# Overflow passes of the expert loop split into an up-projection half and a down-projection half, with earlier release of the w1 and w3 ring slots

A Trainium2 kernel in raw Bass, reviewed for correctness before it was run.

## The reference

~~~python
import math
import jax, jax.numpy as jnp
from jax import lax
import numpy as np
D_MODEL = 1024
BATCH = 1
SEQ = 256
DEPTH = 4
N_MIXERS = 3
N_LAYERS_A = (DEPTH + 2) // 3
N_LAYERS_B = (DEPTH + 1) // 3
N_LAYERS_C = DEPTH // 3
A_HEADS = 8
A_DK = 128
A_DV = 128
A_QK_W = A_HEADS * A_DK
A_V_W = A_HEADS * A_DV
A_CONV = 4
A_CHUNK = 64
A_IN_W = 2 * A_QK_W + 2 * A_V_W + 2 * A_HEADS
B_DH = 64
B_HEADS = D_MODEL // (2 * B_DH)
B_BLOCK = 128
REL_BUCKETS = 32
REL_MAX_DIST = 128
C_CHUNK = 128
C_HALF = 2 * D_MODEL
C_GROUPS = 8
C_GW = C_HALF // C_GROUPS
N_EXPERTS = 16
N_GROUPS = 4
EXPERTS_PER_GROUP = N_EXPERTS // N_GROUPS
TOP_K = 2
D_EXPERT = 512
DN_ALPHA = (2 * DEPTH) ** 0.25
DN_BETA = (8 * DEPTH) ** -0.25
EPS = 1e-5
kernel_name = "hybrid_deltanet_diffattn_gmlp_groupmoe"
def layer_norm(x, g, b):
    xf = x.astype(jnp.float32)
    mu = jnp.mean(xf, -1, keepdims=True)
    var = jnp.mean(jnp.square(xf - mu), -1, keepdims=True)
    return ((xf - mu) * lax.rsqrt(var + EPS) * g + b).astype(x.dtype)
def rms_norm(x, g):
    xf = x.astype(jnp.float32)
    return (xf * lax.rsqrt(jnp.mean(xf * xf, -1, keepdims=True) + EPS) * g).astype(x.dtype)
def l2norm(x):
    xf = x.astype(jnp.float32)
    return xf * lax.rsqrt(jnp.sum(xf * xf, -1, keepdims=True) + 1e-6)
def causal_short_conv(x, w):
    kw = w.shape[0]
    s = x.shape[1]
    xp = jnp.pad(x, ((0, 0), (kw - 1, 0), (0, 0)))
    y = xp[:, 0:s] * w[0]
    for j in range(1, kw):
        y = y + xp[:, j:j + s] * w[j]
    return y
def gated_delta_rule(q, k, v, g, beta):
    b, s, h, dk = q.shape
    dv = v.shape[-1]
    c = A_CHUNK
    n = s // c
    f32 = jnp.float32
    def to_chunks(t):
        t = t.astype(f32).reshape((b, n, c, h) + t.shape[3:])
        return jnp.moveaxis(t, 3, 1)
    q = to_chunks(q) * dk ** -0.5
    k = to_chunks(k)
    v = to_chunks(v)
    beta = to_chunks(beta)
    g = jnp.cumsum(to_chunks(g), axis=-1)
    idx = jnp.arange(c)
    causal = idx[:, None] >= idx[None, :]
    strict = idx[:, None] > idx[None, :]
    decay = jnp.exp(jnp.where(causal, g[..., :, None] - g[..., None, :], -jnp.inf))
    kb = k * beta[..., None]
    a_mat = jnp.where(strict, jnp.einsum('bhncd,bhnmd->bhncm', kb, k) * decay, 0.0)
    rhs = jnp.concatenate([v * beta[..., None], kb * jnp.exp(g)[..., None]], axis=-1)
    sol = lax.linalg.triangular_solve(a_mat + jnp.eye(c, dtype=f32), rhs,
                                      left_side=True, lower=True, unit_diagonal=True)
    u, w = sol[..., :dv], sol[..., dv:]
    attn = jnp.einsum('bhncd,bhnmd->bhncm', q, k) * decay
    q_dec = q * jnp.exp(g)[..., None]
    g_last = g[..., -1]
    k_dec = k * jnp.exp(g_last[..., None] - g)[..., None]
    def step(state, xs):
        attn_c, qd, kd, u_c, w_c, gl = xs
        v_new = u_c - jnp.einsum('bhck,bhkv->bhcv', w_c, state)
        o = jnp.einsum('bhck,bhkv->bhcv', qd, state) + jnp.einsum('bhcm,bhmv->bhcv', attn_c, v_new)
        state = state * jnp.exp(gl)[..., None, None] + jnp.einsum('bhck,bhcv->bhkv', kd, v_new)
        return state, o
    xs = tuple(jnp.moveaxis(t, 2, 0) for t in (attn, q_dec, k_dec, u, w, g_last))
    s0 = jnp.zeros((b, h, dk, dv), f32)
    _, o = lax.scan(step, s0, xs)
    return jnp.transpose(o, (1, 0, 3, 2, 4)).reshape(b, s, h, dv)
def gated_deltanet_mixer(x, w_in, conv_w, a_log, dt_bias, norm_g, w_out):
    b, s, _ = x.shape
    proj = x @ w_in
    qkv, gate, a_raw, b_raw = jnp.split(
        proj, [2 * A_QK_W + A_V_W, 2 * A_QK_W + 2 * A_V_W, 2 * A_QK_W + 2 * A_V_W + A_HEADS], axis=-1)
    qkv = jax.nn.silu(causal_short_conv(qkv, conv_w))
    q, k, v = jnp.split(qkv, [A_QK_W, 2 * A_QK_W], axis=-1)
    q = l2norm(q.reshape(b, s, A_HEADS, A_DK))
    k = l2norm(k.reshape(b, s, A_HEADS, A_DK))
    v = v.reshape(b, s, A_HEADS, A_DV)
    g = -jnp.exp(a_log.astype(jnp.float32)) * jax.nn.softplus(a_raw.astype(jnp.float32) + dt_bias)
    beta = jax.nn.sigmoid(b_raw.astype(jnp.float32))
    o = gated_delta_rule(q, k, v, g, beta)
    o = rms_norm(o, norm_g) * jax.nn.silu(gate.reshape(b, s, A_HEADS, A_DV).astype(jnp.float32))
    return o.reshape(b, s, A_V_W).astype(x.dtype) @ w_out
def rel_position_bucket(rel):
    n = jnp.maximum(rel, 0)
    max_exact = REL_BUCKETS // 2
    large = max_exact + (jnp.log(jnp.maximum(n, 1).astype(jnp.float32) / max_exact)
                         / math.log(REL_MAX_DIST / max_exact) * (REL_BUCKETS - max_exact)).astype(jnp.int32)
    large = jnp.minimum(large, REL_BUCKETS - 1)
    return jnp.where(n < max_exact, n, large)
def diff_attention_mixer(x, w_in, lam, norm_g, w_out, rel_bias, lambda_init):
    b, s, _ = x.shape
    q, k, v = jnp.split(x @ w_in, 3, axis=-1)
    q = q.reshape(b, s, B_HEADS, 2, B_DH)
    k = k.reshape(b, s, B_HEADS, 2, B_DH)
    v = v.reshape(b, s, B_HEADS, 2 * B_DH)
    lamf = lam.astype(jnp.float32)
    lam_full = jnp.exp(jnp.sum(lamf[0] * lamf[1])) - jnp.exp(jnp.sum(lamf[2] * lamf[3])) + lambda_init
    nblk = s // B_BLOCK
    qb = jnp.moveaxis(q.reshape(b, nblk, B_BLOCK, B_HEADS, 2, B_DH), 1, 0)
    kpos = jnp.arange(s)
    def block(args):
        qi, q_blk = args
        qpos = qi * B_BLOCK + jnp.arange(B_BLOCK)
        rel = qpos[:, None] - kpos[None, :]
        bias = rel_bias.astype(jnp.float32)[rel_position_bucket(rel)]
        logits = (jnp.einsum('bqhmd,bkhmd->bhmqk', q_blk, k).astype(jnp.float32) * B_DH ** -0.5
                  + jnp.transpose(bias, (2, 0, 1))[None, :, None])
        logits = jnp.where(rel >= 0, logits, -jnp.inf)
        p = jax.nn.softmax(logits, axis=-1)
        attn = p[:, :, 0] - lam_full * p[:, :, 1]
        return jnp.einsum('bhqk,bkhd->bqhd', attn.astype(v.dtype), v)
    o = lax.map(block, (jnp.arange(nblk), qb))
    o = jnp.moveaxis(o, 0, 1).reshape(b, s, B_HEADS, 2 * B_DH)
    o = rms_norm(o, norm_g) * (1.0 - lambda_init)
    return o.reshape(b, s, D_MODEL).astype(x.dtype) @ w_out
def chunked_gmlp_mixer(x, w_in, ln_g, ln_b, w_s, b_s, w_out):
    b, s, _ = x.shape
    z = jax.nn.gelu(x @ w_in, approximate=False)
    u, v = jnp.split(z, 2, axis=-1)
    v = layer_norm(v, ln_g, ln_b)
    n = s // C_CHUNK
    v = v.reshape(b, n, C_CHUNK, C_GROUPS, C_GW)
    idx = jnp.arange(C_CHUNK)
    w_causal = jnp.where(idx[:, None] >= idx[None, :], w_s, 0.0)
    mixed = jnp.einsum('gts,bnsgc->bntgc', w_causal, v) + jnp.transpose(b_s)[:, :, None]
    return (u * mixed.reshape(b, s, C_HALF)) @ w_out
def grouped_moe(x, w_router, router_bias, w1, w3, w2):
    b, s, d = x.shape
    t = x.reshape(b * s, d)
    scores = jax.nn.sigmoid((t @ w_router).astype(jnp.float32))
    sel = scores + router_bias.astype(jnp.float32)
    grp_score = jnp.sum(lax.top_k(sel.reshape(-1, N_GROUPS, EXPERTS_PER_GROUP), TOP_K)[0], -1)
    best = jnp.argmax(grp_score, -1)
    in_group = (jnp.arange(N_EXPERTS) // EXPERTS_PER_GROUP)[None, :] == best[:, None]
    _, top_idx = lax.top_k(jnp.where(in_group, sel, -jnp.inf), TOP_K)
    top_w = jnp.take_along_axis(scores, top_idx, -1)
    top_w = top_w / jnp.sum(top_w, -1, keepdims=True)
    gates = jnp.einsum('tk,tke->te', top_w, jax.nn.one_hot(top_idx, N_EXPERTS, dtype=jnp.float32))
    out = jnp.zeros_like(t)
    for e in range(N_EXPERTS):
        h = jax.nn.silu(t @ w1[e]) * (t @ w3[e])
        out = out + gates[:, e:e + 1].astype(t.dtype) * (h @ w2[e])
    return out.reshape(b, s, d)
def setup_inputs(seed: int = 0) -> dict:
    key = jax.random.key(seed)
    ks = iter(jax.random.split(key, 40))
    f32 = jnp.float32
    def nrm(shape, scale):
        return jax.random.normal(next(ks), shape, f32) * scale
    def gain(shape):
        return 1.0 + nrm(shape, 0.02)
    nA, nB, nC = N_LAYERS_A, N_LAYERS_B, N_LAYERS_C
    a_decay = jax.random.uniform(next(ks), (nA, A_HEADS), f32, 1.0, 16.0)
    dt = jnp.exp(jax.random.uniform(next(ks), (nA, A_HEADS), f32, math.log(1e-3), math.log(1e-1)))
    return {
        "x": nrm((BATCH, SEQ, D_MODEL), 1.0),
        "ln_mix_g": gain((DEPTH, D_MODEL)),
        "ln_mix_b": nrm((DEPTH, D_MODEL), 0.02),
        "ln_ffn_g": gain((DEPTH, D_MODEL)),
        "ln_ffn_b": nrm((DEPTH, D_MODEL), 0.02),
        "a_w_in": nrm((nA, D_MODEL, A_IN_W), D_MODEL ** -0.5),
        "a_conv": nrm((nA, A_CONV, 2 * A_QK_W + A_V_W), A_CONV ** -0.5),
        "a_a_log": jnp.log(a_decay),
        "a_dt_bias": dt + jnp.log(-jnp.expm1(-dt)),
        "a_norm_g": gain((nA, A_DV)),
        "a_w_out": nrm((nA, A_V_W, D_MODEL), A_V_W ** -0.5 * DN_BETA),
        "b_w_in": nrm((nB, D_MODEL, 3 * D_MODEL), D_MODEL ** -0.5),
        "b_lambda": nrm((nB, 4, B_DH), 0.1),
        "b_norm_g": gain((nB, 2 * B_DH)),
        "b_w_out": nrm((nB, D_MODEL, D_MODEL), D_MODEL ** -0.5 * DN_BETA),
        "rel_bias": nrm((REL_BUCKETS, B_HEADS), 0.2),
        "c_w_in": nrm((nC, D_MODEL, 2 * C_HALF), D_MODEL ** -0.5),
        "c_ln_g": gain((nC, C_HALF)),
        "c_ln_b": nrm((nC, C_HALF), 0.02),
        "c_w_s": nrm((nC, C_GROUPS, C_CHUNK, C_CHUNK), C_CHUNK ** -0.5),
        "c_b_s": gain((nC, C_GROUPS, C_CHUNK)),
        "c_w_out": nrm((nC, C_HALF, D_MODEL), C_HALF ** -0.5 * DN_BETA),
        "w_router": nrm((D_MODEL, N_EXPERTS), D_MODEL ** -0.5),
        "router_bias": nrm((N_EXPERTS,), 0.01),
        "e_w1": nrm((DEPTH, N_EXPERTS, D_MODEL, D_EXPERT), D_MODEL ** -0.5),
        "e_w3": nrm((DEPTH, N_EXPERTS, D_MODEL, D_EXPERT), D_MODEL ** -0.5),
        "e_w2": nrm((DEPTH, N_EXPERTS, D_EXPERT, D_MODEL), D_EXPERT ** -0.5 * DN_BETA),
    }
def reference(x, ln_mix_g, ln_mix_b, ln_ffn_g, ln_ffn_b,
              a_w_in, a_conv, a_a_log, a_dt_bias, a_norm_g, a_w_out,
              b_w_in, b_lambda, b_norm_g, b_w_out, rel_bias,
              c_w_in, c_ln_g, c_ln_b, c_w_s, c_b_s, c_w_out,
              w_router, router_bias, e_w1, e_w3, e_w2):
    h = x
    for i in range(DEPTH):
        kind, j = i % N_MIXERS, i // N_MIXERS
        if kind == 0:
            y = gated_deltanet_mixer(h, a_w_in[j], a_conv[j], a_a_log[j], a_dt_bias[j],
                                     a_norm_g[j], a_w_out[j])
        elif kind == 1:
            lambda_init = 0.8 - 0.6 * math.exp(-0.3 * i)
            y = diff_attention_mixer(h, b_w_in[j], b_lambda[j], b_norm_g[j], b_w_out[j],
                                     rel_bias, lambda_init)
        else:
            y = chunked_gmlp_mixer(h, c_w_in[j], c_ln_g[j], c_ln_b[j], c_w_s[j], c_b_s[j], c_w_out[j])
        h = layer_norm(DN_ALPHA * h + y, ln_mix_g[i], ln_mix_b[i])
        m = grouped_moe(h, w_router, router_bias, e_w1[i], e_w3[i], e_w2[i])
        h = layer_norm(DN_ALPHA * h + m, ln_ffn_g[i], ln_ffn_b[i])
    return h
_drawn_inputs = setup_inputs
def setup_inputs(seed=0):
    import zlib
    import numpy as np
    out = dict(_drawn_inputs(seed))
    spreads = {}
    factors = {'a_norm_g': 2.977, 'b_norm_g': 3.091, 'c_ln_g': 21.365, 'c_ln_b': 46.419, 'c_b_s': 14.085}
    for name, (base, spread) in spreads.items():
        noise = np.random.default_rng([zlib.crc32(name.encode()), seed]).standard_normal(out[name].shape)
        drawn = base * np.exp(spread * noise) if base else spread * noise
        out[name] = __import__('jax').numpy.asarray(drawn.astype(out[name].dtype))
    for name, factor in factors.items():
        out[name] = (out[name] * factor).astype(out[name].dtype)
    return out
~~~

## The kernel before

This version passed the check below.

Parts that the change does not touch are left out, as marked.

~~~python
import math
from contextlib import ExitStack
import concourse.bass as bass
from concourse import mybir
F32 = mybir.dt.float32
ACT = mybir.ActivationFunctionType
ALU = mybir.AluOpType
AX = mybir.AxisListType.X
P = 128
D = 1024
SEQ = 256
TT = SEQ // P
KC = D // P
DEPTH = 4
HEADS = 8
CHUNK = 64
E = 16
GROUPS = 4
DE = 512
SLOTS = 6
UNIT = 4096
ALPHA = float((2 * DEPTH) ** 0.25)
EPS = 1e-5
L2EPS = 1e-6
BIG = 1e30
LEVELS = 6
CAP = 64
PASSES = SEQ // CAP
STEPS = 13
PAIR_TURNS = (1, 1, 4, 2, 1, 1, 1, 1)
REL_BUCKETS = 32
TOEP = 384
C_ID, C_NEG, C_LV, C_CUM, C_BLK, C_TRI, C_CD = 0, 128, 256, 1024, 1152, 1280, 1408
C_IOTA = C_CD + E
C_SB = C_IOTA + 2 * CAP
C_OH = C_SB
C_FLIP = C_OH + TOEP
C_ALL = C_FLIP + P
ALL_KINDS = tuple(i % 3 for i in range(DEPTH))
class Turns:
    def __init__(self):
        self.count = [0] * 8
        self.at = {}
    def take(self, bank, *key):
        self.at[key] = (bank, self.count[bank])
        self.count[bank] += 1
    def loop(self, key, per_pass, passes):
        self.at[key] = list(self.count)
        self.count = [c + n * passes for c, n in zip(self.count, per_pass)]
def plan(kinds, with_moe, w):
    turns, units = Turns(), []
# ... lines 52 to 64 left out
    for i, kind in enumerate(kinds):
        j = kinds[:i].count(kind)
        if kind == 0:
            win = w["a_w_in"][j]
# ... lines 69 to 165 left out
def trunk(nc, w, out, kinds=ALL_KINDS, with_moe=True):
    at, units = plan(kinds, with_moe, w)
    n_layers = len(kinds)
    with ExitStack() as ctx:
        def sb(name, shape):
            return ctx.enter_context(nc.sbuf_tensor(name, shape, F32))
        def sem(name):
            return ctx.enter_context(nc.semaphore(name))
        ring = [sb(f"ring{s}", [P, 8, 512]) for s in range(SLOTS)]
        H = sb("H", [P, TT, D])
        HT = sb("HT", [P, KC, SEQ])
        gB = sb("gB", [P, D])
        bB = sb("bB", [P, D])
        K_ = sb("consts_sb", [P, C_SB])
# ... lines 180 to 207 left out
        rs = sb("rs", [P, 4, TT])
        gates = sb("gates", [P, TT, E])
        place = sb("place", [P, TT, PASSES * (E + 2)])
        counts = ctx.enter_context(nc.sbuf_tensor("counts", [1, E], mybir.dt.int32))
        abr = sb("abr", [P, 8, TT, HEADS])
# ... lines 213 to 216 left out
        sm = sb("sm", [P, HEADS, 8])
        def view(lo, a, b):
            return work[:, lo:lo + a * b].rearrange("p (a b) -> p a b", a=a)
        qT, kT, vT = view(0, HEADS, SEQ), view(2048, HEADS, SEQ), view(4096, HEADS, SEQ)
        gate = view(6144, TT, D)
        Ktok, Vtok = view(8192, HEADS, P), view(9216, HEADS, P)
        AT, attnT = view(10240, HEADS, P), view(11264, HEADS, P)
        T, Ti = view(12288, HEADS, P), view(13312, HEADS, P)
        Y, S = view(14336, HEADS, P), view(15360, HEADS, P)
        AM, DT = view(16384, HEADS, P), view(17408, HEADS, P)
        NWT, kd, kG, vnew, EGB = T, Y, AM, DT, Y
        cv = [work[:, 12288 + 256 * n:12544 + 256 * n] for n in range(4)]
        sq = [work[:, 13312 + 512 * n:13824 + 512 * n] for n in range(2)]
        lnr = [work[:, 14336 + 512 * n:14848 + 512 * n] for n in range(2)]
        O = vT
        OT = kT
        TB = work[:, 8192:8192 + HEADS * TOEP].rearrange("p (h k) -> p h k", h=HEADS)
        TBr = work[:, 15360:18432]
        flip = work[:, 11264:11392]
        L = [work[:, 11264 + 768 * n:11264 + 768 * n + 768].rearrange("p (m k) -> p m k", m=2) for n in range(2)]
        PA = [work[:, 12800 + 384 * n:12800 + 384 * n + 384] for n in range(2)]
        PT = [work[:, 13568 + 384 * n:13568 + 384 * n + 384] for n in range(2)]
        bO = view(14336, HEADS, SEQ)
        Vb = view(6144, TT, D)
        bOT = view(4096, HEADS, SEQ)
        u_ = view(0, TT, 2048)
        v_ = view(4096, TT, 2048)
        gC, bC = work[:, 8192:10240], work[:, 10240:12288]
        ws = view(12288, HEADS, P)
        wsT = view(13312, HEADS, P)
        uT = view(4096, 16, SEQ)
        iota2 = K_[:, C_IOTA:C_IOTA + 2 * CAP]
        XH = view(0, TT, D)
        rt = view(8192, 8, TT * E)
        rg = view(8448, 8, TT * GROUPS)
        sel, selg, selgT = view(2048, TT, 2 * CAP), view(2304, TT, 2 * CAP), work[:, 2560:2816]
        x_ = view(2816, KC, 2 * CAP)
        sil, h_, hT = work[:, 3840:4352], work[:, 4352:4864], view(4864, 4, CAP)
        y_ = work[:, 5120:6144]
        m_sel, m_selg = view(6144, TT, CAP), view(6272, TT, 2 * CAP)
        m_x = view(6528, KC, CAP)
        m_sil, m_h, m_turned, m_y = [work[:, 8704 + 512 * n:9216 + 512 * n] for n in range(4)]
        bank = [ctx.enter_context(nc.psum_tensor(f"bank{b}", [P, 512], F32)) for b in range(8)]
        filled = [sem(f"filled{b}") for b in range(8)]
        drained = [sem(f"drained{b}") for b in range(8)]
        slot_in = [sem(f"slot_in{s}") for s in range(SLOTS)]
        params_in = sem("params_in")
        cols_ready = sem("cols_ready")
        masks_in = sem("masks_in")
        x_ready = sem("x_ready")
        rows_in = sem("rows_in")
        rel_out = sem("rel_out")
        toep_in = sem("toep_in")
        cpar_in = sem("cpar_in")
        consts_set = sem("consts_set")
        var_ready = sem("var_ready")
        rstd_ready = sem("rstd_ready")
# ... lines 274 to 329 left out
        def wait_data(eng, *key):
            b, n = at[key]
            eng.wait_ge(filled[b], n + 1)
            return bank[b]
        def wait_copy(eng, *key):
            b, n = at[key]
            eng.wait_ge(drained[b], n + 1)
        def emptied(ins, *key):
            ins.then_inc(drained[at[key][0]], 1)
        scratch = nc.dram_tensor("toeplitz_rows", [HEADS, TOEP], F32, kind="Internal").ap()
        lnp = {1: ("ln_mix_g", "ln_mix_b"), 0: ("ln_ffn_g", "ln_ffn_b")}
        block = ctx.enter_context(nc.Block())
        @block.sync
        def _(sp):
            def load(s, src):
                sp.dma_start(ring[s][:, :, :] if len(src.shape) == 3 and src.shape[1] == 8
                             else ring[s][:, :, :].rearrange("p a b -> p (a b)").rearrange("p (m n) -> p m n", m=4), src).then_inc(slot_in[s], 16)
            def expert_src(i, e, part):
                if part == 2:
                    return w["e_w2"][i, e].rearrange("(m p) n -> p m n", p=P)
                return w["e_w1" if part == 0 else "e_w3"][i, e].rearrange("(k p) n -> p k n", p=P)
            def release(last, back=0):
                if last[0] == "moe":
                    _, i, j, part = last
                    sp.wait_ge(filled[3], at[("moe", i)][3] + E - 2 + j + 1)
                else:
                    b, n = at[last]
                    sp.wait_ge(filled[b], n + 1)
            n = 0
            held = []
            for src, last in units:
                if n == 1:
                    sp.wait_ge(params_in, N_PARAMS)
                if isinstance(src, str):
                    i = last
                    for j in range(2):
                        for part in range(3):
                            if n >= SLOTS:
                                release(held[n - SLOTS])
                            load(n % SLOTS, expert_src(i, j, part))
                            held.append(("moe", i, j, part))
                            n += 1
                    first = at[("moe", i)]
                    with sp.Fori(1, E // 2) as it:
                        for j in range(2):
                            for part in range(3):
                                sp.wait_ge(filled[3], it * 2 + (first[3] - 2 + j + 1))
                                load((n + 3 * j + part) % SLOTS, expert_src(i, it * 2 + j, part))
                    held += [("moe", i, j, part) for _ in range(E // 2 - 1) for j in range(2) for part in range(3)]
                    n += 6 * (E // 2 - 1)
                    continue
                if n >= SLOTS:
                    release(held[n - SLOTS])
                load(n % SLOTS, src)
                held.append(last)
                n += 1
            for tt in range(TT):
                sp.wait_ge(h_ready, 2 * (2 * n_layers - (0 if with_moe else n_layers)) + tt + 1)
                sp.dma_start(out[0, tt * P:(tt + 1) * P, :], H[:, tt, :]).then_inc(out_done, 16)
            sp.wait_ge(out_done, 16 * TT)
        phases = []
        for i in range(n_layers):
# ... lines 392 to 395 left out
        def bcast(src, n):
            return bass.AP(tensor=src.tensor, offset=src.offset, ap=[[0, P], [1, n]])
        @block.gpsimd
        def _(pool):
# ... lines 400 to 407 left out
            for tt in range(TT):
                pool.tensor_scalar(H[:, tt, :], H[:, tt, :], ALPHA, None, ALU.mult).then_inc(h_ready, 1)
            ph = 0
            def residual(phase, which, i):
                nonlocal ph
                g, b = lnp[which]
                if ph:
                    own.wait()
                else:
                    wait_data(pool, "cols")
                    pool.wait_ge(rel_out, 16)
# ... lines 419 to 422 left out
                if phase == last_phase:
                    return
                src = XH if which else H
                if src is H:
                    for k in range(KC):
# ... lines 428 to 436 left out
                for tt in range(TT):
                    pool.tensor_scalar(H[:, tt, :], H[:, tt, :], ALPHA, None, ALU.mult).then_inc(h_ready, 1)
            def delta(i, j):
                for n in range(8):
# ... lines 441 to 464 left out
        def _(act):
# ... lines 466 to 515 left out
            def delta(i, j):
# ... lines 517 to 523 left out
                def silu(c):
                    wait_copy(act, "conv", i, c)
                    dst = (qT, kT)[c // 8][:, c % 8, :]
                    a(dst, cv[c % 4], ACT.Silu).then_inc(silu_qkv, 1)
                def tap(c):
                    ps = wait_data(act, "conv", i, c)
# ... lines 530 to 554 left out
                for n in range(2):
                    a(vT[:, 4 * n:4 * n + 4, :], vT[:, 4 * n:4 * n + 4, :], ACT.Silu).then_inc(silu_qkv, 1)
                for nh in range(2):
                    for tt in range(TT):
                        wait_copy(act, "gate", i, tt, nh)
                a(gate[:, :, :], gate[:, :, :], ACT.Silu).then_inc(gate_silu, 1)
                act.wait_ge(gcol_ready, j + 1)
                own.then(a(gsc[:, 4, :, :], gsc[:, 0, :, :], ACT.Exp))
# ... lines 563 to 605 left out
            def attention(i, j):
# ... lines 607 to 613 left out
                for lo, n, off in ((0, P, P), (P, SEQ, 0)):
                    act.dma_start(TBr.rearrange("p (h k) -> p h k", h=HEADS)[:, :, lo:lo + n],
                                  bass.AP(tensor=scratch.tensor, offset=off, ap=[[1, P], [TOEP, HEADS], [1, n]])).then_inc(toep_in, 16)
                for c in range(16):
                    ps = wait_data(act, "qkT", i, c)
                    emptied(a((qT, kT)[c // 8][:, c % 8, :], ps[:, 0:SEQ], ACT.Copy, scale=0.125 if c < 8 else 1.0), "qkT", i, c)
                for nh in range(2):
                    for tt in range(TT):
# ... lines 622 to 637 left out
            def gmlp(i, j):
# ... lines 639 to 643 left out
                for u in (4, 5, 6, 7, 0, 1, 2, 3):
                    for tt in range(TT):
                        ps = wait_data(act, "z", i, u, tt)
                        dst = v_[:, tt, (u - 4) * 512:(u - 3) * 512] if u >= 4 else u_[:, tt, u * 512:(u + 1) * 512]
                        emptied(a(dst, ps[:, :], ACT.Gelu), "z", i, u, tt)
                    if u == 7:
                        ln_rstd()
                for g in range(0, 8, 2):
                    ps = wait_data(act, "uT", i, g)
                    emptied(a(uT[:, 2 * g:2 * g + 2, :], ps[:, :].rearrange("p (a b) -> p a b", a=2), ACT.Copy), "uT", i, g)
            def experts(i):
                ahead(ACT.Exp)
                emptied(a(rt[:, 0, :], wait_data(act, "rt", i)[:, 0:TT * E], ACT.Exp, scale=-1.0), "rt", i)
                wait_copy(act, "rank", i)
                first = at[("moe", i)]
                with act.Fori(0, E // 2) as it:
                    for j in range(2):
                        count = act.value_load(counts[0:1, bass.ds(it * 2 + j, 1)], min_val=0, max_val=SEQ)
                        act.wait_ge(filled[2], it * 4 + (first[2] + 2 * j + 1))
                        a(sil[CAP:, :], bank[2][0:CAP, :], ACT.Silu).then_inc(silu_h, 1)
                        act.wait_ge(filled[2], it * 4 + (first[2] + 2 * j + 2))
                        a(selgT[:, j * P:(j + 1) * P], bank[2][:, 0:P], ACT.Copy)
                        a(hT, bank[2][:, SEQ:].rearrange("p (m c) -> p m c", m=4), ACT.Copy).then_inc(drained[2], 1)
                        for n in range(1, PASSES):
                            with act.If(count > CAP * n):
                                b0 = act.snap(steps_done)
                                act.wait_ge(baton, b0 + 5)
                                a(m_sil[CAP:, :], bank[5][0:CAP, :], ACT.Silu).then_inc(baton, 1)
                                act.wait_ge(baton, b0 + 8)
                                a(m_turned, bank[6][:, :], ACT.Copy).then_inc(baton, 1)
                                act.wait_ge(baton, b0 + 10)
                                a(m_y, bank[7][:, :], ACT.Copy).then_inc(baton, 1)
                                act.reg_add(steps_done, steps_done, STEPS)
                        act.wait_ge(filled[3], it * 2 + (first[3] + j + 1))
                        for nh in range(2):
                            ins = a(y_[CAP * j:CAP * (j + 1), nh * 512:(nh + 1) * 512], bank[3][nh * CAP:(nh + 1) * CAP, :], ACT.Copy)
                        ins.then_inc(drained[3], 1)
            steps_done = act.alloc_register("steps_done_act")
            act.reg_mov(steps_done, 1)
            ht_chunks(0)
            act.wait_ge(params_in, N_PARAMS)
            emptied(a(relrow[:, :], wait_data(act, "relrow")[0:HEADS, 0:TOEP], ACT.Copy), "relrow")
            wait_copy(act, "relrow")
            act.dma_start(scratch, relrow[:, :]).then_inc(rel_out, 16)
            nn = 0
            for i, kind in enumerate(kinds):
                j = kinds[:i].count(kind)
                if kind == 0:
                    delta(i, j)
# ... lines 693 to 695 left out
                elif kind == 1:
# ... lines 697 to 699 left out
                    nn += 1
                else:
                    gmlp(i, j)
                ln_rstd()
# ... lines 704 to 711 left out
        def _(dve):
            v = nc.vector
            own = Chain(dve, v_chain)
            def ht_chunks(phase):
                for k in range(1, KC, 2):
                    ps = wait_data(dve, "ht", phase, k)
                    if phase == 0:
                        emptied(v.tensor_copy(HT[:, k, :], ps[:, 0:SEQ]), "ht", phase, k)
                    else:
                        c = (0 if phase % 2 else 2) * 32 + (phase - 1) // 2 * 8 + k
                        emptied(v.tensor_scalar(HT[:, k, :], ps[:, 0:SEQ], lncols[:, c:c + 1], lncols[:, c + 32:c + 33],
                                                ALU.mult, ALU.add), "ht", phase, k)
# ... lines 724 to 766 left out
            def heads_norm(nn, X, gain, scale):
                for tt in range(TT):
                    own.wait()
                    own.link(v.tensor_tensor(X2, X(tt), X(tt), ALU.mult))
                    ins = v.tensor_reduce(ssq[:, 0, tt, :], X2, AX, ALU.add)
                    own.then(ins) if tt < TT - 1 else ins.then_inc(ss_ready, 1)
                for tt in range(TT):
                    own.then(v.tensor_tensor(X(tt), X(tt), gain(tt), ALU.mult))
# ... lines 775 to 901 left out
            def attention(i, j, lam_init):
# ... lines 903 to 913 left out
                for h in range(HEADS + 1):
                    if h < HEADS:
# ... lines 916 to 924 left out
                        own.link(v.tensor_reduce(sm[:, h, 2:4], Lh[:, :, P:TOEP], AX, ALU.max))
                        v.tensor_scalar(sm[:, h, 0:4], sm[:, h, 0:4], -1.0, None, ALU.mult).then_inc(nmax, 1)
                    if h >= 1:
                        g = h - 1
# ... lines 929 to 965 left out
            def route(i):
                wait_copy(dve, "rt", i)
                R = [rt[:, n, :] for n in range(8)]
# ... lines 969 to 1007 left out
            def rank(i):
                ps = wait_data(dve, "rank", i)
                v.tensor_copy(counts[0:1, :], ps[0:1, 2 * E:3 * E])
                p0 = place[:, :, 0:E]
                own.link(v.tensor_tensor(p0, ps[:, 0:TT * E].rearrange("p (t e) -> p t e", t=TT),
                                         rt[:, 7, :].rearrange("p (t e) -> p t e", t=TT), ALU.mult))
                for n in range(PASSES - 1, -1, -1):
                    ins = v.tensor_scalar(place[:, :, n * (E + 2):n * (E + 2) + E], p0, -1.0 - CAP * n, None, ALU.add)
                    if n:
                        own.then(ins)
                emptied(ins, "rank", i)
                wait_copy(dve, "rank", i)
            def experts(i, nres):
                route(i)
                rank(i)
                first = at[("moe", i)]
                def columns(first_col, cap):
                    return lncols[:, first_col:first_col + KC].unsqueeze(2).to_broadcast([P, KC, cap])
                g_col, b_col = KC * i, 32 + KC * i
                iota = iota2[:, 0:CAP]
                def part(b):
                    tt, nh = (b - 4) // 2, (b - 4) % 2
                    return H[:, tt, nh * 512:(nh + 1) * 512]
                def pair_x(g):
                    sl = x_[:, 4 * g:4 * g + 4, :]
                    v.tensor_tensor(sl, bank[g][:, :].rearrange("p (k c) -> p k c", k=4),
                                    lncols[:, g_col + 4 * g:g_col + 4 * g + 4].unsqueeze(2).to_broadcast([P, 4, 2 * CAP]), ALU.mult).then_inc(x_scaled, 1)
                def pair_x_shift(g):
                    sl = x_[:, 4 * g:4 * g + 4, :]
                    v.tensor_tensor(sl, sl, lncols[:, b_col + 4 * g:b_col + 4 * g + 4].unsqueeze(2).to_broadcast([P, 4, 2 * CAP]),
                                    ALU.add).then_inc(drained[g], 1)
                for tt in range(TT):
                    for j in range(2):
                        ins = v.tensor_scalar(sel[:, tt, CAP * j:CAP * (j + 1)], iota, place[:, tt, j:j + 1], None, ALU.is_equal)
                ins.then_inc(sel_ready, 1)
                for g in range(2):
                    wait_data(dve, "first", i, g)
                    pair_x(g)
                for g in range(2):
                    dve.wait_ge(x_scaled, (E + 2) * i + g + 1)
                    pair_x_shift(g)
                dve.wait_ge(h_ready, 2 * nres)
                with dve.Fori(0, E // 2) as it:
                    for tt in range(TT):
                        for j in range(2):
                            v.tensor_scalar(selg[:, tt, CAP * j:CAP * (j + 1)], iota, place[:, tt, bass.ds(it * 2 + j, 1)],
                                            gates[:, tt, bass.ds(it * 2 + j, 1)], ALU.is_equal, ALU.mult)
                            ins = v.tensor_scalar(sel[:, tt, CAP * j:CAP * (j + 1)], iota, place[:, tt, bass.ds(it * 2 + (j + 2), 1)], None, ALU.is_equal)
                    ins.then_inc(sel_ready, 1)
                    for j in range(2):
                        count = dve.value_load(counts[0:1, bass.ds(it * 2 + j, 1)], min_val=0, max_val=SEQ)
                        dve.wait_ge(silu_h, it * 2 + (E * i + j + 1))
                        v.tensor_tensor(h_[CAP:, :], bank[2][CAP:, :], sil[CAP:, :], ALU.mult).then_inc(drained[2], 1)
                        if j:
                            for g in range(2):
                                dve.wait_ge(filled[g], it + (first[g] + 1))
                                pair_x(g)
                            for g in range(2):
                                dve.wait_ge(x_scaled, it * 2 + ((E + 2) * i + g + 3))
                                pair_x_shift(g)
                        for n in range(1, PASSES):
                            with dve.If(count > CAP * n):
                                b0 = dve.snap(steps_done)
                                dve.wait_ge(baton, b0)
                                for tt in range(TT):
                                    at_n = place[:, tt, bass.ds(it * 2 + (n * (E + 2) + j), 1)]
                                    v.tensor_scalar(m_selg[:, tt, :], iota2, at_n, gates[:, tt, bass.ds(it * 2 + j, 1)], ALU.is_equal, ALU.mult)
                                    ins = v.tensor_scalar(m_sel[:, tt, :], iota, at_n, None, ALU.is_equal)
                                ins.then_inc(baton, 1)
                                dve.wait_ge(baton, b0 + 2)
                                v.tensor_tensor(m_x, bank[4][:, :].rearrange("p (k c) -> p k c", k=KC), columns(g_col, CAP), ALU.mult).then_inc(baton, 1)
                                dve.wait_ge(baton, b0 + 3)
                                v.tensor_tensor(m_x, m_x, columns(b_col, CAP), ALU.add).then_inc(baton, 1)
                                dve.wait_ge(baton, b0 + 6)
                                v.tensor_tensor(m_h[CAP:, :], bank[5][CAP:, :], m_sil[CAP:, :], ALU.mult).then_inc(baton, 1)
                                dve.wait_ge(baton, b0 + 12)
                                for b in range(4, 8):
                                    dve.wait_ge(drained[b], it + first[b])
                                    ins = v.tensor_tensor(part(b), bank[b][:, :], part(b), ALU.add)
                                ins.then_inc(baton, 1)
                                dve.reg_add(steps_done, steps_done, STEPS)
                    steps = dve.snap(steps_done)
                    dve.wait_ge(baton, steps)
                    for b in range(4, 8):
                        dve.wait_ge(drained[b], it + first[b])
                        dve.wait_ge(filled[b], it + (first[b] + 1))
                        v.tensor_tensor(part(b), bank[b][:, :], part(b), ALU.add).then_inc(drained[b], 1)
                for b in range(4, 8):
                    dve.wait_ge(drained[b], first[b] + E // 2)
                    block_stats(H, (b - 4) // 2, (b - 4) % 2)
            steps_done = dve.alloc_register("steps_done_dve")
            dve.reg_mov(steps_done, 1)
            v.memset(place[:, :, :], -1.0).then_inc(baton, 1)
            dve.wait_ge(baton, 1)
            ht_chunks(0)
            dve.wait_ge(params_in, N_PARAMS)
# ... lines 1104 to 1111 left out
            for i, kind in enumerate(kinds):
                j = kinds[:i].count(kind)
                if kind == 0:
                    delta(i, j)
                    X2 = view(8192, HEADS, P)
                    heads_norm(nn, lambda tt: O[:, :, tt * P:(tt + 1) * P],
                               lambda tt: gate[:, tt, :].rearrange("p (h d) -> p h d", h=HEADS), 1.0)
                    heads_out_T(i, nn, OT)
                    nn += 1
                elif kind == 1:
                    lam_init = 0.8 - 0.6 * math.exp(-0.3 * i)
                    attention(i, j, lam_init)
                    X2 = view(11264, HEADS, P)
                    heads_norm(nn, lambda tt: bO[:, :, tt * P:(tt + 1) * P],
                               lambda tt: bngb[:, :].unsqueeze(1).to_broadcast([P, HEADS, P]), 1.0 - lam_init)
                    heads_out_T(i, nn, bOT)
                    nn += 1
                else:
                    gmlp(i, j)
                dve.wait_ge(h_ready, 2 * nres)
# ... lines 1132 to 1143 left out
        def _(pe):
# ... lines 1145 to 1151 left out
            def done(ins, *key):
                ins.then_inc(filled[at[key][0]], 1)
            def next_unit():
                nonlocal unit_n
# ... lines 1156 to 1196 left out
            def delta(i, j):
# ... lines 1198 to 1221 left out
                for tt in range(TT):
# ... lines 1223 to 1247 left out
                    for lv in range(1, LEVELS):
                        for hg in range(2):
                            ps = fill("Y", i, tt, lv, hg)
                            pe.wait_ge(masked, 20 * j + 10 * tt + 2 * (lv - 1) + hg + 1)
                            wait_copy(pe, "T0", i, tt, hg) if lv == 1 else wait_copy(pe, "T", i, tt, lv - 1, hg)
                            for h in range(4 * hg, 4 * hg + 4):
                                ins = mm(ps[:, (h % 4) * P:(h % 4 + 1) * P], AM[:, h, :], T[:, h, :], start=True, stop=True)
# ... lines 1255 to 1280 left out
                    for c in range(2):
                        rr = slice(64 * c, 64 * c + 64)
                        last = (tt, c) == (TT - 1, 1)
                        for hg in range(2):
# ... lines 1285 to 1290 left out
                            if (tt, c) != (0, 0):
                                wait_copy(pe, "su", i, *((tt, 0) if c else (tt - 1, 1)), hg)
                            for h in range(4 * hg, 4 * hg + 4):
                                mm(po[rr, (h % 4) * P:(h % 4 + 1) * P], qT[:, h, tt * P + 64 * c:tt * P + 64 * c + 64], S[:, h, :],
# ... lines 1295 to 1393 left out
            def experts(i):
# ... lines 1395 to 1410 left out
                def gather(g):
                    for k in range(4):
                        for tt in range(TT):
                            ins = mm(bank[g][:, k * 2 * CAP:(k + 1) * 2 * CAP], XH[:, tt, (4 * g + k) * P:(4 * g + k + 1) * P], sel[:, tt, :],
                                     start=tt == 0, stop=tt == TT - 1)
                    return ins
                def up(b, x, w1, w3):
                    for k in range(KC):
                        for lo, wt in ((0, w1), (CAP, w3)):
                            ins = mm(bank[b][lo:lo + CAP, :], x[:, k, :], wt[:, k, :], start=k == 0, stop=k == KC - 1, skip_group_check=True)
                    return ins
                def turn(b, columns, h):
                    for n, tile in enumerate(columns):
                        tr(bank[b][:, n * P:(n + 1) * P], tile, ident)
                    for m in range(4):
                        c = SEQ + m * CAP
                        ins = tr(bank[b][:, c:c + CAP], h[CAP:, m * P:(m + 1) * P], ident[CAP:, CAP:])
                    return ins
                def down(b, h, w2):
                    for m in range(4):
                        for nh in range(2):
                            ins = mm(bank[b][nh * CAP:(nh + 1) * CAP, :], h[:, m, :], w2[:, m, nh * 512:(nh + 1) * 512],
                                     start=m == 0, stop=m == 3, skip_group_check=True)
                    return ins
                first = at[("moe", i)]
                pe.wait_ge(sel_ready, (E // 2 + 1) * i + 1)
                for g in range(2):
                    fill("first", i, g)
                    done(gather(g), "first", i, g)
                wait_copy(pe, "rank", i)
                with pe.Fori(0, E // 2) as it:
                    for j in range(2):
                        s1, s3, s2 = [(unit_n + 3 * j + n) % SLOTS for n in range(3)]
                        c1, c3, c2 = [(unit_n + 3 * j + n) // SLOTS for n in range(3)]
                        w2 = ring[s2][:, :, :].rearrange("p a b -> p (a b)").rearrange("p (m n) -> p m n", m=4)
                        count = pe.value_load(counts[0:1, bass.ds(it * 2 + j, 1)], min_val=0, max_val=SEQ)
                        def free(b, n):
                            pe.wait_ge(drained[b], it * PAIR_TURNS[b] + (first[b] + n))
                        if not j:
                            free(0, 0)
                            free(1, 0)
                        pe.wait_ge(slot_in[s1], it * 16 + 16 * (c1 + 1))
                        pe.wait_ge(slot_in[s3], it * 16 + 16 * (c3 + 1))
                        free(2, 2 * j)
                        up(2, x_[:, :, CAP * j:CAP * (j + 1)], ring[s1], ring[s3]).then_inc(filled[2], 1)
                        if not j:
                            pe.wait_ge(sel_ready, it + ((E // 2 + 1) * i + 2))
                        gather(j).then_inc(filled[j], 1)
                        free(2, 2 * j + 1)
                        turn(2, [selg[:, j, :]], h_).then_inc(filled[2], 1)
                        pe.wait_ge(slot_in[s2], it * 16 + 16 * (c2 + 1))
                        free(2, 2 * j + 2)
                        free(3, j)
                        for n in range(1, PASSES):
                            with pe.If(count > CAP * n):
                                b0 = pe.snap(steps_done)
                                for b in range(4, 8):
                                    free(b, 0)
                                pe.wait_ge(baton, b0 + 1)
                                for k in range(KC):
                                    for tt in range(TT):
                                        ins = mm(bank[4][:, k * CAP:(k + 1) * CAP], XH[:, tt, k * P:(k + 1) * P], m_sel[:, tt, :], start=tt == 0, stop=tt == TT - 1)
                                ins.then_inc(baton, 1)
                                pe.wait_ge(baton, b0 + 4)
                                up(5, m_x, ring[s1], ring[s3]).then_inc(baton, 1)
                                pe.wait_ge(baton, b0 + 7)
                                turn(6, [m_selg[:, tt, :] for tt in range(TT)], m_h).then_inc(baton, 1)
                                pe.wait_ge(baton, b0 + 9)
                                down(7, m_turned[:, SEQ:].rearrange("p (m c) -> p m c", m=4), w2).then_inc(baton, 1)
                                pe.wait_ge(baton, b0 + 11)
                                for tt in range(TT):
                                    for nh in range(2):
                                        rr = slice(nh * CAP, (nh + 1) * CAP)
                                        ins = mm(bank[4 + 2 * tt + nh][:, :], m_turned[rr, tt * P:(tt + 1) * P], m_y[rr, :], start=True, stop=True)
                                ins.then_inc(baton, 1)
                                pe.wait_ge(baton, b0 + STEPS)
                                pe.reg_add(steps_done, steps_done, STEPS)
                        down(3, hT, w2).then_inc(filled[3], 1)
                    free(3, 2)
                    for tt in range(TT):
                        for nh in range(2):
                            b = 4 + 2 * tt + nh
                            free(b, 0)
                            mm(bank[b][:, :], selgT[:, tt * P:(tt + 1) * P], y_[:, nh * 512:(nh + 1) * 512], start=True, stop=True).then_inc(filled[b], 1)
                unit_n += 3 * E
            steps_done = pe.alloc_register("steps_done_pe")
            pe.reg_mov(steps_done, 1)
            pe.wait_ge(masks_in, 16)
            pe.wait_ge(x_ready, 16)
            ht_chunks(0)
            pe.wait_ge(params_in, N_PARAMS)
            pe.wait_ge(consts_set, 4)
            ps = fill("cols")
            tr(ps[:, 0:P], lnrows[:, :], ident)
# ... lines 1505 to 1510 left out
            for i, kind in enumerate(kinds):
                j = kinds[:i].count(kind)
                if kind == 0:
                    delta(i, j)
                    heads_out(i, nn, O, OT)
                    nn += 1
                elif kind == 1:
                    attention(i, j)
                    heads_out(i, nn, bO, bOT)
                    nn += 1
                else:
                    gmlp(i, j)
                lnn += 1
# ... lines 1524 to 1533 left out
N_PARAMS = 16 * 21
def constants():
    import numpy as np
    c = np.zeros((P, C_ALL), np.float32)
    m, t = np.arange(P)[:, None], np.arange(P)[None, :]
    same = m // CHUNK == t // CHUNK
    c[:, C_ID:C_ID + P] = m == t
# ... lines 1541 to 1557 left out
_INS = ["x", "ln_mix_g", "ln_mix_b", "ln_ffn_g", "ln_ffn_b", "a_w_in", "a_conv", "a_a_log", "a_dt_bias", "a_norm_g",
        "a_w_out", "b_w_in", "b_lambda", "b_norm_g", "b_w_out", "rel_bias", "c_w_in", "c_ln_g", "c_ln_b", "c_w_s",
        "c_b_s", "c_w_out", "w_router", "router_bias", "e_w1", "e_w3", "e_w2"]
def kernel(**inputs):
# ... lines 1562 to 1567 left out
    w = {name[3:]: nc.dram_tensor(name, a.shape, mybir.dt.from_np(a.dtype), kind="ExternalInput").ap()
         for name, a in arrays.items()}
    out = nc.dram_tensor("out", [1, SEQ, D], F32, kind="ExternalOutput").ap()
# ... lines 1571 to 1574 left out
~~~

## The change

The 13-step overflow pass for experts with more than 64 tokens becomes two halves. A 7-step half gathers, projects up and forms `m_h[n]` right after the main up-projection. A 6-step half turns, projects down and adds into H. With every use of w1 and w3 now before the main `turn(2, ...)`, the loader can refill those two slots on `filled[2]` instead of waiting for the down-projection on `filled[3]`. Each pass gets its own `m_selg[n]` and `m_h[n]` so that its results last until the second half.

~~~diff
--- before.py
+++ after.py
@@ -25,9 +25,10 @@
 BIG = 1e30
 LEVELS = 6
 CAP = 64
 PASSES = SEQ // CAP
-STEPS = 13
+H_STEPS = 7
+Y_STEPS = 6
 PAIR_TURNS = (1, 1, 4, 2, 1, 1, 1, 1)
 REL_BUCKETS = 32
 TOEP = 384
 C_ID, C_NEG, C_LV, C_CUM, C_BLK, C_TRI, C_CD = 0, 128, 256, 1024, 1152, 1280, 1408
@@ -252,11 +253,12 @@
         sel, selg, selgT = view(2048, TT, 2 * CAP), view(2304, TT, 2 * CAP), work[:, 2560:2816]
         x_ = view(2816, KC, 2 * CAP)
         sil, h_, hT = work[:, 3840:4352], work[:, 4352:4864], view(4864, 4, CAP)
         y_ = work[:, 5120:6144]
-        m_sel, m_selg = view(6144, TT, CAP), view(6272, TT, 2 * CAP)
-        m_x = view(6528, KC, CAP)
-        m_sil, m_h, m_turned, m_y = [work[:, 8704 + 512 * n:9216 + 512 * n] for n in range(4)]
+        m_sel, m_x = view(6144, TT, CAP), view(6272, KC, CAP)
+        m_sil, m_turned, m_y = [work[:, 8704 + 512 * n:9216 + 512 * n] for n in range(3)]
+        m_selg = [None] + [view(10240 + 256 * n, TT, 2 * CAP) for n in range(PASSES - 1)]
+        m_h = [None] + [work[:, 11008 + 512 * n:11520 + 512 * n] for n in range(PASSES - 1)]
         bank = [ctx.enter_context(nc.psum_tensor(f"bank{b}", [P, 512], F32)) for b in range(8)]
         filled = [sem(f"filled{b}") for b in range(8)]
         drained = [sem(f"drained{b}") for b in range(8)]
         slot_in = [sem(f"slot_in{s}") for s in range(SLOTS)]
@@ -350,9 +352,13 @@
                 return w["e_w1" if part == 0 else "e_w3"][i, e].rearrange("(k p) n -> p k n", p=P)
             def release(last, back=0):
                 if last[0] == "moe":
                     _, i, j, part = last
-                    sp.wait_ge(filled[3], at[("moe", i)][3] + E - 2 + j + 1)
+                    first = at[("moe", i)]
+                    if part == 2:
+                        sp.wait_ge(filled[3], first[3] + E - 2 + j + 1)
+                    else:
+                        sp.wait_ge(filled[2], first[2] + 2 * E - 4 + 2 * j + 2)
                 else:
                     b, n = at[last]
                     sp.wait_ge(filled[b], n + 1)
             n = 0
@@ -372,9 +378,12 @@
                     first = at[("moe", i)]
                     with sp.Fori(1, E // 2) as it:
                         for j in range(2):
                             for part in range(3):
-                                sp.wait_ge(filled[3], it * 2 + (first[3] - 2 + j + 1))
+                                if part == 2:
+                                    sp.wait_ge(filled[3], it * 2 + (first[3] - 2 + j + 1))
+                                else:
+                                    sp.wait_ge(filled[2], it * 4 + (first[2] - 4 + 2 * j + 2))
                                 load((n + 3 * j + part) % SLOTS, expert_src(i, it * 2 + j, part))
                     held += [("moe", i, j, part) for _ in range(E // 2 - 1) for j in range(2) for part in range(3)]
                     n += 6 * (E // 2 - 1)
                     continue
@@ -660,21 +669,25 @@
                     for j in range(2):
                         count = act.value_load(counts[0:1, bass.ds(it * 2 + j, 1)], min_val=0, max_val=SEQ)
                         act.wait_ge(filled[2], it * 4 + (first[2] + 2 * j + 1))
                         a(sil[CAP:, :], bank[2][0:CAP, :], ACT.Silu).then_inc(silu_h, 1)
+                        for n in range(1, PASSES):
+                            with act.If(count > CAP * n):
+                                b0 = act.snap(steps_done)
+                                act.wait_ge(baton, b0 + 5)
+                                a(m_sil[CAP:, :], bank[5][0:CAP, :], ACT.Silu).then_inc(baton, 1)
+                                act.reg_add(steps_done, steps_done, H_STEPS)
                         act.wait_ge(filled[2], it * 4 + (first[2] + 2 * j + 2))
                         a(selgT[:, j * P:(j + 1) * P], bank[2][:, 0:P], ACT.Copy)
                         a(hT, bank[2][:, SEQ:].rearrange("p (m c) -> p m c", m=4), ACT.Copy).then_inc(drained[2], 1)
                         for n in range(1, PASSES):
                             with act.If(count > CAP * n):
                                 b0 = act.snap(steps_done)
-                                act.wait_ge(baton, b0 + 5)
-                                a(m_sil[CAP:, :], bank[5][0:CAP, :], ACT.Silu).then_inc(baton, 1)
-                                act.wait_ge(baton, b0 + 8)
+                                act.wait_ge(baton, b0 + 1)
                                 a(m_turned, bank[6][:, :], ACT.Copy).then_inc(baton, 1)
-                                act.wait_ge(baton, b0 + 10)
+                                act.wait_ge(baton, b0 + 3)
                                 a(m_y, bank[7][:, :], ACT.Copy).then_inc(baton, 1)
-                                act.reg_add(steps_done, steps_done, STEPS)
+                                act.reg_add(steps_done, steps_done, Y_STEPS)
                         act.wait_ge(filled[3], it * 2 + (first[3] + j + 1))
                         for nh in range(2):
                             ins = a(y_[CAP * j:CAP * (j + 1), nh * 512:(nh + 1) * 512], bank[3][nh * CAP:(nh + 1) * CAP, :], ACT.Copy)
                         ins.then_inc(drained[3], 1)
@@ -1057,8 +1070,24 @@
                     for j in range(2):
                         count = dve.value_load(counts[0:1, bass.ds(it * 2 + j, 1)], min_val=0, max_val=SEQ)
                         dve.wait_ge(silu_h, it * 2 + (E * i + j + 1))
                         v.tensor_tensor(h_[CAP:, :], bank[2][CAP:, :], sil[CAP:, :], ALU.mult).then_inc(drained[2], 1)
+                        for n in range(1, PASSES):
+                            with dve.If(count > CAP * n):
+                                b0 = dve.snap(steps_done)
+                                dve.wait_ge(baton, b0)
+                                for tt in range(TT):
+                                    at_n = place[:, tt, bass.ds(it * 2 + (n * (E + 2) + j), 1)]
+                                    v.tensor_scalar(m_selg[n][:, tt, :], iota2, at_n, gates[:, tt, bass.ds(it * 2 + j, 1)], ALU.is_equal, ALU.mult)
+                                    ins = v.tensor_scalar(m_sel[:, tt, :], iota, at_n, None, ALU.is_equal)
+                                ins.then_inc(baton, 1)
+                                dve.wait_ge(baton, b0 + 2)
+                                v.tensor_tensor(m_x, bank[4][:, :].rearrange("p (k c) -> p k c", k=KC), columns(g_col, CAP), ALU.mult).then_inc(baton, 1)
+                                dve.wait_ge(baton, b0 + 3)
+                                v.tensor_tensor(m_x, m_x, columns(b_col, CAP), ALU.add).then_inc(baton, 1)
+                                dve.wait_ge(baton, b0 + 6)
+                                v.tensor_tensor(m_h[n][CAP:, :], bank[5][CAP:, :], m_sil[CAP:, :], ALU.mult).then_inc(baton, 1)
+                                dve.reg_add(steps_done, steps_done, H_STEPS)
                         if j:
                             for g in range(2):
                                 dve.wait_ge(filled[g], it + (first[g] + 1))
                                 pair_x(g)
@@ -1067,26 +1096,14 @@
                                 pair_x_shift(g)
                         for n in range(1, PASSES):
                             with dve.If(count > CAP * n):
                                 b0 = dve.snap(steps_done)
-                                dve.wait_ge(baton, b0)
-                                for tt in range(TT):
-                                    at_n = place[:, tt, bass.ds(it * 2 + (n * (E + 2) + j), 1)]
-                                    v.tensor_scalar(m_selg[:, tt, :], iota2, at_n, gates[:, tt, bass.ds(it * 2 + j, 1)], ALU.is_equal, ALU.mult)
-                                    ins = v.tensor_scalar(m_sel[:, tt, :], iota, at_n, None, ALU.is_equal)
-                                ins.then_inc(baton, 1)
-                                dve.wait_ge(baton, b0 + 2)
-                                v.tensor_tensor(m_x, bank[4][:, :].rearrange("p (k c) -> p k c", k=KC), columns(g_col, CAP), ALU.mult).then_inc(baton, 1)
-                                dve.wait_ge(baton, b0 + 3)
-                                v.tensor_tensor(m_x, m_x, columns(b_col, CAP), ALU.add).then_inc(baton, 1)
-                                dve.wait_ge(baton, b0 + 6)
-                                v.tensor_tensor(m_h[CAP:, :], bank[5][CAP:, :], m_sil[CAP:, :], ALU.mult).then_inc(baton, 1)
-                                dve.wait_ge(baton, b0 + 12)
+                                dve.wait_ge(baton, b0 + 5)
                                 for b in range(4, 8):
                                     dve.wait_ge(drained[b], it + first[b])
                                     ins = v.tensor_tensor(part(b), bank[b][:, :], part(b), ALU.add)
                                 ins.then_inc(baton, 1)
-                                dve.reg_add(steps_done, steps_done, STEPS)
+                                dve.reg_add(steps_done, steps_done, Y_STEPS)
                     steps = dve.snap(steps_done)
                     dve.wait_ge(baton, steps)
                     for b in range(4, 8):
                         dve.wait_ge(drained[b], it + first[b])
@@ -1455,8 +1472,21 @@
                         up(2, x_[:, :, CAP * j:CAP * (j + 1)], ring[s1], ring[s3]).then_inc(filled[2], 1)
                         if not j:
                             pe.wait_ge(sel_ready, it + ((E // 2 + 1) * i + 2))
                         gather(j).then_inc(filled[j], 1)
+                        for n in range(1, PASSES):
+                            with pe.If(count > CAP * n):
+                                b0 = pe.snap(steps_done)
+                                free(4, 0)
+                                free(5, 0)
+                                pe.wait_ge(baton, b0 + 1)
+                                for k in range(KC):
+                                    for tt in range(TT):
+                                        ins = mm(bank[4][:, k * CAP:(k + 1) * CAP], XH[:, tt, k * P:(k + 1) * P], m_sel[:, tt, :], start=tt == 0, stop=tt == TT - 1)
+                                ins.then_inc(baton, 1)
+                                pe.wait_ge(baton, b0 + 4)
+                                up(5, m_x, ring[s1], ring[s3]).then_inc(baton, 1)
+                                pe.reg_add(steps_done, steps_done, H_STEPS)
                         free(2, 2 * j + 1)
                         turn(2, [selg[:, j, :]], h_).then_inc(filled[2], 1)
                         pe.wait_ge(slot_in[s2], it * 16 + 16 * (c2 + 1))
                         free(2, 2 * j + 2)
@@ -1465,28 +1495,22 @@
                             with pe.If(count > CAP * n):
                                 b0 = pe.snap(steps_done)
                                 for b in range(4, 8):
                                     free(b, 0)
-                                pe.wait_ge(baton, b0 + 1)
-                                for k in range(KC):
-                                    for tt in range(TT):
-                                        ins = mm(bank[4][:, k * CAP:(k + 1) * CAP], XH[:, tt, k * P:(k + 1) * P], m_sel[:, tt, :], start=tt == 0, stop=tt == TT - 1)
-                                ins.then_inc(baton, 1)
+                                pe.wait_ge(baton, b0)
+                                turn(6, [m_selg[n][:, tt, :] for tt in range(TT)], m_h[n]).then_inc(baton, 1)
+                                pe.wait_ge(baton, b0 + 2)
+                                down(7, m_turned[:, SEQ:].rearrange("p (m c) -> p m c", m=4), w2).then_inc(baton, 1)
                                 pe.wait_ge(baton, b0 + 4)
-                                up(5, m_x, ring[s1], ring[s3]).then_inc(baton, 1)
-                                pe.wait_ge(baton, b0 + 7)
-                                turn(6, [m_selg[:, tt, :] for tt in range(TT)], m_h).then_inc(baton, 1)
-                                pe.wait_ge(baton, b0 + 9)
-                                down(7, m_turned[:, SEQ:].rearrange("p (m c) -> p m c", m=4), w2).then_inc(baton, 1)
-                                pe.wait_ge(baton, b0 + 11)
                                 for tt in range(TT):
                                     for nh in range(2):
                                         rr = slice(nh * CAP, (nh + 1) * CAP)
                                         ins = mm(bank[4 + 2 * tt + nh][:, :], m_turned[rr, tt * P:(tt + 1) * P], m_y[rr, :], start=True, stop=True)
                                 ins.then_inc(baton, 1)
-                                pe.wait_ge(baton, b0 + STEPS)
-                                pe.reg_add(steps_done, steps_done, STEPS)
+                                pe.reg_add(steps_done, steps_done, Y_STEPS)
                         down(3, hT, w2).then_inc(filled[3], 1)
+                    steps = pe.snap(steps_done)
+                    pe.wait_ge(baton, steps)
                     free(3, 2)
                     for tt in range(TT):
                         for nh in range(2):
                             b = 4 + 2 * tt + nh
~~~

## The check

The check is the build for the chip, then a run in the instruction-level simulator with its race detector on. The run must end, and the outputs must be finite and agree with the reference within bounds. The ways it can end:

A. it passes
B. a data race: two accesses to the same memory (SBUF, PSUM or DRAM) that nothing orders, a PSUM bank conflict among them
C. a semaphore race: a wait that different increments can meet, or an increment or clear that is not ordered with a wait and can change what the wait sees
D. deadlock or hang: instructions wait on each other for ever, whether the build finds the cycle, the simulator stops, or the run times out
E. NaN or inf turns up in an output or on the way
F. wrong values: finite, but they differ from the reference by more than the check allows
G. a read of memory that was never written or still holds another tile's data, or an access out of bounds
H. the build refuses the kernel: no space, an operand or instruction that the hardware rules do not allow, or a check of the builder such as low-precision accumulation
I. the chip stops the program with an error

## The review, before the run

**Baton counts.** The baton starts at 1 from the `place` memset, and every `steps_done` starts at 1.
- First half: DVE selects (+1), PE gather (+2), DVE scale (+3), DVE shift (+4), PE up (+5), ACT Silu (+6), DVE `m_h` (+7). That is `H_STEPS = 7`.
- Second half: PE turn (+1), ACT `m_turned` (+2), PE down (+3), ACT `m_y` (+4), PE expand (+5), DVE add (+6). That is `Y_STEPS = 6`.

Each wait names the preceding value, so two increments never compete. PE, ACT and DVE all run every first half of an expert, then every second half, under the same `count` tests. For a count of 150 each engine adds 7+7+6+6.

**Deadlock.** PE's first half needs DVE past its `h_` multiply. That multiply needs ACT's `silu_h`, which needs only the main `up`. ACT's first half precedes its wait for `turn(2)`, and PE's last first-half step does not wait for ACT. `free(4, 0)` and `free(5, 0)` need `drained >= it + first`, which DVE supplies at the end of the previous trip. DVE's `pair_x` at j=1 needs `gather(0)` and `gather(1)`, both issued before PE's first half there. No cycle found.

**PSUM banks.**
- Bank 4 is rewritten by the next gather only after that pass's +1. DVE gives it after reading the old contents.
- Bank 5 is rewritten at +4 of the next pass, after the previous `m_h`.
- Banks 4 to 7 are overwritten by PE's expansion at +4, after ACT has read banks 6 and 7.
- PE drops `pe.wait_ge(baton, b0 + STEPS)`. The next second half instead begins with `pe.wait_ge(baton, b0)`, and a following first half waits for `b0 + 1`.
- The trip's closing matmuls are covered by the new `steps = pe.snap(steps_done)` and `pe.wait_ge(baton, steps)`. The early `down(3, ...)` touches only bank 3.

**SBUF scratch.** `m_sel` is 6144–6272 and `m_x` is 6272–6784. `m_sil`, `m_turned` and `m_y` are 8704–10240. `m_selg[1..3]` is 10240–11008 and `m_h[1..3]` is 11008–12544. None overlaps another, the live router scratch (8192–8512) or `y_` (5120–6144). Other views of `work` reach 18432, so there is room.

Before j=1 rewrites `m_selg[n]` or `m_h[n]`, `dve.wait_ge(baton, b0)` covers all j=0 second halves. Only `m_h[n][CAP:, :]` is written, and `turn` reads only `h[CAP:, ...]`.

**Ring release.** `filled[2]` gains four per pair: up 1, turn 2, up 3, turn 4. For w1 and w3, pair `it` waits for `it * 4 + first[2] - 4 + 2 * j + 2`, the previous pair's turn of the same j. It follows both `up(2)` and every `up(5)` in PE order.

After the loop, `first[2] + 2 * E - 4 + 2 * j + 2` gives 28+2 and 28+4, the last pair's turns. The w2 slot keeps its `filled[3]` wait, after the overflow downs. PE waited for `slot_in` before reading, so the earlier DMA into that slot has landed.

**Same-engine hazards.** The H updates keep `dve.wait_ge(drained[b], it + first[b])`, and successive overflow adds are separated by the baton. The `m_x` scale and shift stay separated by `b0 + 3`.

**Numerics.** The operands and the order of additions into H are unchanged.

**Least trust.** The scratch now extends from 10752 to 12544, across `flip`, `bC`, `attnT`, `cv[0]` and the start of `ws`. Some loads into those views are not shown. A load issued during the experts could collide with `m_h`. ACT-issued loads follow ACT's own baton waits, and Pool reaches the next mixer only after the final normalisation. The old scratch already lay over `gC` and part of `bC`. A second, smaller doubt is register pressure from twice as many `If` bodies and snaps per engine. Both look closed or unlikely.

A 0.87, B 0.04, C 0.01, D 0.02, E 0.005, F 0.015, G 0.01, H 0.025, I 0.005

Forecast: A

## The result

The version passed the check.

## Why

The version passed. No run with a part left out is shown, so the reasons below come from the code, and the slips named are not run.

**Baton arithmetic.** The baton and each `steps_done` start at 1. A first half makes 7 increments: DVE four, PE two, ACT one. A second half makes 6: PE three, ACT two, DVE one. These match `H_STEPS = 7` and `Y_STEPS = 6`. Every wait names the value left by the step before it, and all three engines use the same `count > CAP * n` tests. A count of 150 takes passes 1 and 2, so the order is 7, 7, 6, 6 on each engine. A total of 8 for the first half would leave the next wait unmet for ever. A total of 6 would let the next pass start one step early.

**Results carried between the halves.** All first halves of an expert run before any of its second halves. With one shared `m_h`, pass 2 would replace pass 1's data before `turn(6, ...)` read it. The values would be finite and wrong. The lists `m_selg` and `m_h`, indexed by `n`, prevent that. For j=1, `dve.wait_ge(baton, b0)` holds the rewrite until all of j=0's second halves have ended.

**Banks 4 to 7.** The old `pe.wait_ge(baton, b0 + STEPS)` made PE wait for DVE's add into H. The new code has three substitutes:
- the next second half starts with `pe.wait_ge(baton, b0)`;
- the next first half waits for `b0 + 1`;
- the closing matmuls follow `steps = pe.snap(steps_done)` and `pe.wait_ge(baton, steps)`.

The last is essential. `free(b, 0)` counts only `drained[b]` from before this trip, and the overflow add does not increment `drained`. Without the closing wait, PE could write a bank while DVE still read it.

**Ring slots.** Each pair puts four increments on `filled[2]`: up, turn, up, turn. The loader waits for `it * 4 + (first[2] - 4 + 2 * j + 2)`, which for `it` = 1 gives first+2 and first+4, the two turns of pair 0. Six loads per pair over six slots mean that the slot's last user is the same j and part one pair earlier. PE issues every `up(5, ...)` before that turn. The PSUM page of the Trainium skill says that matmuls start and complete in program order, so the turn's increment covers those reads. A wait ending in `2 * j + 1` would name the main up, and a load could overwrite w1 or w3 before `up(5, ...)` read it. The w2 slot stays on `filled[3]`, after every `down(7, ...)`.

**Progress.** ACT's first half stands before its wait for `turn(2)`, and DVE's stands before its `pair_x`. PE's first half waits for DVE steps and for earlier drains of banks 4 and 5, and these need nothing later from PE. No cycle forms.

**Not settled.** The routing counts are not shown, so it is unknown which overflow passes ran. The code that fills `work` views overlapping the enlarged scratch, such as `bC`, `flip` and `ws`, is left out.

## On a chip

The simulator pass leaves open inputs that send other token counts to an expert, and whether the earlier ring release saves any time; nothing shown covers either. That an increment on the turn covers the earlier `up(5, ...)` reads rests on the skill's statement that matmuls complete in program order.

## The review in hindsight

The forecast was right. The deciding step was to find a replacement for the removed `pe.wait_ge(baton, b0 + STEPS)` at each later writer of banks 4 to 7, ending with `pe.wait_ge(baton, steps)` before the closing matmuls. Counting `filled[2]` as four per pair and matching each wait to a turn settled the ring release.

One real weakness lies under "Least trust". The review says that ACT-issued loads follow ACT's own baton waits. ACT's last such wait is `b0 + 3`, before the expansion that still reads `m_turned` and `m_y`. The stronger line is `act.wait_ge(filled[3], it * 2 + (first[3] + j + 1))`: `down(3, ...)` follows every overflow matmul in PE order, so ACT leaves the loop only after all PE reads of the overflow scratch. The remark that Pool arrives late rests on lines left out, so it was not closed by code; the pass only supports it.

## What to carry to other kernels

When a guarded phase is split in two, recount the increments of each half, and check that every engine takes the same branches in the same order. Give each pass its own buffer for whatever must survive until the second half. When a trailing wait is removed, list every later writer of the banks it protected and find the wait that now covers each. When a buffer is released earlier, check that the release hangs on the completion of an engine instruction that cannot complete before the reading engine's last read has; being issued later is not enough, as with an increment on a trailing nop.
